# A change to a kernel

A Trainium2 kernel in raw Bass. Each change is traced through the code before it is run; then its result is given, and at the end why.

## The inputs

From the reference program:

~~~python
D_MODEL = 1024
BATCH = 1
SEQ = 256
DEPTH = 1
DEC_BATCH = 1
DEC_SEQ = 64
PAST_LEN = 128
CHUNK = 64
A_HEADS = 8
A_DK = 128
A_DV = 128
D_A = A_HEADS * A_DK
D_B = D_MODEL // 2
CONV_K = 31
N_EXPERTS = 16
N_GROUPS = 4
EXP_PER_GROUP = N_EXPERTS // N_GROUPS
TOP_K = 2
D_FF = D_MODEL
MASK_SCORE = -1.0e4
N_IN = 4 * D_A + 2 * D_B + 2 * D_MODEL
SPLITS = [D_A, 2 * D_A, 3 * D_A, 4 * D_A, 4 * D_A + D_B, 4 * D_A + 2 * D_B,
          4 * D_A + 2 * D_B + D_MODEL]
DN_ALPHA = (2 * DEPTH) ** 0.25
DN_BETA = (8 * DEPTH) ** -0.25
LN_EPS = 1e-5
kernel_name = "hgrn2_conformer_gated_moe_stream_step"
_drawn_inputs = setup_inputs
def setup_inputs(seed: int = 0) -> dict:
    key = jax.random.key(seed)
    ks = jax.random.split(key, 32)
    n = lambda i, s: jax.random.normal(ks[i], s, jnp.float32)
    return {
        "x_prompt": n(0, (BATCH, SEQ, D_MODEL)),
        "x_sample": n(1, (DEC_BATCH, DEC_SEQ, D_MODEL)),
        "state_hgrn": 0.3 * n(2, (DEPTH, DEC_BATCH, A_HEADS, A_DK, A_DV)),
        "state_conv": 0.5 * n(3, (DEPTH, DEC_BATCH, CONV_K - 1, D_B)),
        "ln_in_g": 1.0 + 0.05 * n(4, (D_MODEL,)),
        "ln_in_b": 0.05 * n(5, (D_MODEL,)),
        "w_in": n(6, (DEPTH, D_MODEL, N_IN)) * D_MODEL ** -0.5,
        "lb_logits": 0.5 * n(7, (DEPTH, D_A)),
        "hg_norm_g": 1.0 + 0.05 * n(8, (DEPTH, A_DV)),
        "w_o_a": n(9, (DEPTH, D_A, D_MODEL)) * (D_A ** -0.5 * DN_BETA),
        "conv_w": n(10, (DEPTH, CONV_K, D_B)) * CONV_K ** -0.5,
        "conv_b": 0.02 * n(11, (DEPTH, D_B)),
        "cn_g": 1.0 + 0.05 * n(12, (DEPTH, D_B)),
        "cn_b": 0.05 * n(13, (DEPTH, D_B)),
        "w_o_b": n(14, (DEPTH, D_B, D_MODEL)) * (D_B ** -0.5 * DN_BETA),
        "w_out": n(15, (DEPTH, D_MODEL, D_MODEL)) * (D_MODEL ** -0.5 * DN_BETA),
        "ln1_g": 1.0 + 0.05 * n(16, (DEPTH, D_MODEL)),
        "ln1_b": 0.05 * n(17, (DEPTH, D_MODEL)),
        "w_router": n(18, (D_MODEL, N_EXPERTS)) * D_MODEL ** -0.5,
        "router_bias": 0.01 * n(19, (N_EXPERTS,)),
        "w_gate_e": n(20, (DEPTH, N_EXPERTS, D_MODEL, D_FF)) * D_MODEL ** -0.5,
        "w_up_e": n(21, (DEPTH, N_EXPERTS, D_MODEL, D_FF)) * D_MODEL ** -0.5,
        "w_down_e": n(22, (DEPTH, N_EXPERTS, D_FF, D_MODEL)) * (D_FF ** -0.5 * DN_BETA),
        "ln2_g": 1.0 + 0.05 * n(23, (DEPTH, D_MODEL)),
        "ln2_b": 0.05 * n(24, (DEPTH, D_MODEL)),
    }
def setup_inputs(seed=0):
    import zlib
    import numpy as np
    out = dict(_drawn_inputs(seed))
    spreads = {}
    factors = {'state_hgrn': 6.875, 'hg_norm_g': 4.051, 'conv_b': 4.279, 'cn_g': 4.054, 'cn_b': 3.331}
    for name, (base, spread) in spreads.items():
        noise = np.random.default_rng([zlib.crc32(name.encode()), seed]).standard_normal(out[name].shape)
        drawn = base * np.exp(spread * noise) if base else spread * noise
        out[name] = __import__('jax').numpy.asarray(drawn.astype(out[name].dtype))
    for name, factor in factors.items():
        out[name] = (out[name] * factor).astype(out[name].dtype)
    return out
~~~

## The kernel

This version passes the check below. Parts that the changes do not touch are left out, as marked.

~~~python
from contextlib import ExitStack
import concourse.bass as bass
from concourse import mybir
F32 = mybir.dt.float32
F32R = mybir.dt.float32r
BF16 = mybir.dt.bfloat16
I32 = mybir.dt.int32
ALU = mybir.AluOpType
ACT = mybir.ActivationFunctionType
AX_X = mybir.AxisListType.X
P = 128
D = 1024
KT = D // P
SEQ, DEC = 256, 64
T = SEQ + DEC
HEADS = 8
DB = 512
CT = DB // P
TAPS = 31
HALO = TAPS - 1
UW = HALO + SEQ + HALO + DEC
CW = UW - HALO
NE = 16
GR = 4
CAP = 64
PAIRS = NE // 2
# ... lines 27 to 34 left out
ALPHA = 2.0 ** 0.25
QSCALE = float(P) ** -0.5
MASK_SCORE = -1.0e4
TILES = [(0, 128), (128, 128), (256, 64)]
LV = [64, 32, 16, 8, 4, 2, 1]
BLK = 64
LW = 7 * BLK
LEVEL_BANKS = [4, 5, 2]
NG = 12
XO = [0] + [256 + i * T for i in range(6)]
# ... lines 45 to 51 stand in the diff
    c = np.zeros((P, CWID), np.float32)
    c[:, 0:P] = np.eye(P)
    c[:, COFF["reset"]:COFF["reset"] + T] = 1.0
    for t0, _ in TILES:
        c[:, COFF["reset"] + t0] = 0.0
    c[:, COFF["tri"]:COFF["tri"] + P] = np.triu(np.ones((P, P)), 1)
    c[:, COFF["i64"]:COFF["i64"] + CAP] = np.arange(1, CAP + 1)
    c[:, COFF["i16"]:COFF["i16"] + NE] = np.arange(NE)
    c[:, COFF["i4"]:COFF["i4"] + GR] = np.arange(GR)
# ... lines 61 to 63 left out
    return c, np.stack(m, 1).reshape(P, LW).astype(np.float32)
X_COPIES = ("T1", "T3", "L0", "L1", "T6", "L2", "L3", "L4", "L5", "L6", "L7")
ORDER = [2, 0, 1]
X1_BANKS = [6, 7, 4, 5, 0, 1]
LOGIT_BANKS = [6, 7, 4]
# ... lines 69 to 72 left out
class Chain:
# ... lines 74 to 77 left out
    def __call__(self, ins):
        self.n += 1
        ins.then_inc(self.sem, 1)
# ... lines 81 to 83 left out
def signal(eng, ins, sem, value):
    ins.then_inc(sem, 1)
    eng.wait_ge(sem, value)
def build(nc, a, o):
    with ExitStack() as ctx:
        def sb(name, shape, dt=F32):
            return ctx.enter_context(nc.sbuf_tensor(name, shape, dt))
        def sem(name):
            return ctx.enter_context(nc.semaphore(name))
        with ExitStack() as early:
            x_at, w_at = 8 * D, 16 * D
            split_t, split_x, _, split_w = (early.enter_context(nc.sbuf_tensor(name, [P, n], F32R)) for name, n in (
                ("split_t", x_at), ("split_x", 2 * KT * T), ("split_gap", w_at - x_at - 2 * KT * T), ("split_w", 8 * D)))
        ring = sb("ring", [P, RING, 2, 4, D])
        wring = ring[:, :, :, :, :].rearrange("p g b k n -> p (g b k n)").rearrange("p (g m k n) -> p g m k n", g=SLOTS, m=2, k=2)
        QN = D // 4
# ... lines 100 to 102 left out
        cst = sb("cst", [P, CWID])
        ones_t = sb("ones", [P, P])
        ones = ones_t[:, :]
        xT = sb("xT", [P, KT, T])
        mid = sb("mid", [P, KT * T + CT * CW + 4 * P])
# ... lines 108 to 117 stand in the diff
        utail = sb("utail", [P, CT, 2, HALO])
        stats = sb("stats", [P, 3, 2, 6])
        mv = sb("mv", [P, 3, 2])
        rstd3 = sb("rstd3", [P, 3])
        shift0 = sb("shift0", [P, 1])
        one1 = sb("one1", [P, 1])
        eps1 = sb("eps1", [P, 1])
        AR = 15824
        OUT_AT = 9024
        with ExitStack() as early:
            mix_r = early.enter_context(nc.sbuf_tensor("mix_r", [P, 2 * KT * T], F32R))
            _, out_hi, _, one_r, out_lo = (early.enter_context(nc.sbuf_tensor(name, [P, n], F32R)) for name, n in (
                ("mix_gap", OUT_AT - 2 * KT * T), ("out_hi", D), ("pick_gap", 768), ("one_r", 384), ("out_lo", D)))
        ar = sb("ar", [P, AR])
        ps = ctx.enter_context(nc.psum_tensor("ps", [P, 8, 512], F32))
        def carve(first, *sizes):
            out, at = [], first
            for n in sizes:
                out.append(ar[:, at:at + n])
                at += n
            assert at <= AR, at
            return out
# ... lines 140 to 143 left out
        i16 = cst[:, COFF["i16"]:COFF["i16"] + NE]
        i4 = cst[:, COFF["i4"]:COFF["i4"] + GR]
        x0f, _, maskf = carve(0, 3 * D, 2 * D + DB + P, LW)
        x0 = x0f.rearrange("p (t n) -> p t n", t=3)
        ucf, sgu_f, acc, alI = carve(9100, CT * UW, 2 * T, CW, P)
        uc = ucf.rearrange("p (b n) -> p b n", b=CT)
        sgu = sgu_f.rearrange("p (b n) -> p b n", b=2)
        (hq, hk, hV, he, hw, hls, hb, heb, hqeb, hkde, hkT, hAM, hAS, hSA, hosq, hrs, hebl, _, hSst, hSo) = carve(
            0, 2 * T, 2 * T, 384, T, T, T, T, T, T, T, 384, 3 * LW, 384, P, T, T, 4, 892, 2 * P, 2 * P)
        two = lambda v: v.rearrange("p (b n) -> p b n", b=2)
        hq, hk, hSst, hSo, hebl = two(hq), two(hk), two(hSst), two(hSo), two(hebl)
# ... lines 155 to 162 stand in the diff
        sgb = sgbf.rearrange("p (k n) -> p k n", k=KT)
        sgl = carve(2 * KT * T, KT * T)[0].rearrange("p (k n) -> p k n", k=KT)
        t12 = t12f.rearrange("p (b n) -> p b n", b=2)
# ... lines 166 to 172 stand in the diff
        g2 = mid[:, 3 * D:4 * D]
        x1T = xT
        b2, yaccf, _, _, L16, S16, Z16, M16, N16, O1, O2, GT16, PS6, G3, G4, rt, cur0, cnt, cnti, eXT0, eh, spare, ehT, eos, ePm, _, low_at, gs, cur1, _, n0, n1, n2, half_at = carve(
            0, D, 3 * D, KT * NE, NE, *[48] * 8, 72, 24, 24, 144, 12, 20, 8, KT * P, D, D, KT * P, D, 768, 384, D, 2, 12, 2, D, D, D, 512)
# ... lines 177 to 181 left out
        APART = 3 * D + 512
        apart = [carve(AR - APART, APART)[0], xT_flat[:, 2 * KT * P:2 * KT * P + 512]]
# ... lines 184 to 186 left out
        oneT, hiF, gs = one_r[:, :].rearrange("p (t n) -> p t n", t=3), out_hi[:, :].bitcast(F32), gs[:, 0:1]
        wrt = wrt.rearrange("p (k n) -> p k n", k=KT)
        L16, S16, Z16, M16, N16, O1, O2, GT16 = (v.rearrange("p (t n) -> p t n", t=3) for v in (L16, S16, Z16, M16, N16, O1, O2, GT16))
        PS6 = PS6.rearrange("p (m s) -> p m s", s=6)
        G3 = G3.rearrange("p (t g) -> p t g", t=6)
        G4 = G4.rearrange("p (t g) -> p t g", t=6)
# ... lines 193 to 195 left out
        stats4 = carve(4 * D + KT * NE + NE + 3 * NE, 72)[0].rearrange("p (t c s) -> p t c s", t=3, c=4)
        const_in, ident_in, params_in = (sem(n) for n in ("const_in", "ident_in", "params_in"))
        wf_in, wq_in = sem("wf_in"), sem("wq_in")
        x_in = [sem(f"x_in{t}") for t in range(3)]
        setup_done, dve_step, act_step = sem("setup_done"), sem("dve_step"), sem("act_step")
        var0, rstd0, x0_mid, x0_ready, x0T_done = (sem(n) for n in ("var0", "rstd0", "x0_mid", "x0_ready", "x0T_done"))
        wu_in = [sem(f"wu_in{c}") for c in range(CT)]
# ... lines 203 to 220 left out
        norm_in, router_in = (sem(n) for n in ("norm_in", "router_in"))
        mix_done, var1, rstd1, x1_ready, x1T_done, x1T_sb = (sem(n) for n in ("mix_done", "var1", "rstd1", "x1_ready", "x1T_done", "x1T_sb"))
# ... lines 223 to 225 left out
        logit_done, route_step, lexp_ready, pos_done, routed = (
            sem(n) for n in ("logit_done", "route_step", "lexp_ready", "pos_done", "routed"))
# ... lines 228 to 237 left out
        place, before, turn = {}, {}, {}
# ... lines 239 to 257 left out
        SLOT, PC = 8 * D, D
        xhF, xh = parts(split_x, 0, KT * T)
        _, xl = parts(split_x, KT * T, KT * T)
        whF, wh = parts(split_w, 0, 3 * PC)
        _, wl = parts(split_w, 3 * PC, 3 * PC)
# ... lines 263 to 291 left out
        def _(sp):
# ... lines 293 to 319 left out
            def load_apart(g, h):
                cut = slice(0, APART) if h == 0 else slice(APART, 4 * D)
                sp.dma_start(apart[h], source(g)[:, cut]).then_inc(group_in[place[g]], 16)
# ... lines 323 to 330 left out
            def load_extra(x, blocks):
                for j in blocks:
                    sp.dma_start(extra[x][j], source(EXTRA[x])[:, j * D:(j + 1) * D]).then_inc(extra_in, 16)
# ... lines 334 to 342 left out
            sp.dma_start(maskf, a["masks"]).then_inc(const_in, 16)
            sp.wait_ge(x0T_done, KT)
            for b in range(2):
# ... lines 346 to 351 stand in the diff
                    sp.wait_ge(h["v_done"], 2 * i + b - 1)
                    load_head(i, b)
                    sp.wait_ge(h["so_ready"], 2 * i + b - 1)
# ... lines 355 to 383 left out
            sp.dma_start(gb1[:, 0, :], bcast(a["ln1_g"][0], D)).then_inc(norm_in, 16)
            sp.dma_start(gb1[:, 1, :], bcast(a["ln1_b"][0], D)).then_inc(norm_in, 16)
# ... lines 386 to 388 left out
            for t in range(2):
                sp.dma_start(x1[:, t, :], xp[t]).then_inc(x_in[t], 16)
            sp.wait_ge(yb_done, 8)
# ... lines 392 to 398 stand in the diff
            sp.wait_ge(mix_done, 3)
            load_place(0)
            load_place(4)
            sp.wait_ge(mix_done, 4)
            load_place(1)
# ... lines 404 to 420 stand in the diff
            for g in range(PAIRS * PARTS - 4, PAIRS * PARTS):
                sp.wait_ge(e["group_used"], before[g] + 1)
# ... lines 423 to 440 left out
            for t, (t0, c) in enumerate(TILES):
                sp.wait_ge(y_ready, t + 1)
                dst = o["y_prompt"][0, t0:t0 + c] if t < 2 else o["y_sample"][0]
# ... lines 444 to 446 left out
        def _(pe):
            def mm(out, lhsT, rhs, start, stop):
                return pe.matmul(out, lhsT, rhs, start=start, stop=stop)
            pe.wait_ge(ident_in, 16)
            for t, (ready, value) in enumerate(((x0_mid, 2), (x0_ready, 1), (x0_ready, 2))):
                t0, n = TILES[t]
# ... lines 453 to 480 left out
            def cur_q(i, b, first):
                pe.wait_ge(wlo_ready, 2 * (2 * i + b) + 2)
                if not first:
                    pe.wait_ge(h["q_sb"], 2 * i + b)
                project(1, piece(wh, 1), piece(wl, 1)).then_inc(h["q_done"], 1)
            def value_tile(b, t):
                t0, n = TILES[t]
# ... lines 488 to 548 left out
            def rms(i, b, bank=3):
                n1 = 2 * i + b
                pe.wait_ge(h["q_sb" if bank == 1 else "v_sb"], n1 + 2)
                pe.wait_ge(h["osq_ready"], n1 + 1)
                mm(ps[:, bank, 0:T], ones, hosq, True, True).then_inc(h["rms_done"], 1)
# ... lines 554 to 580 left out
                project(U_BANKS[c][0], u_hi[c % 2][0][1], u_lo[c % 2][0][1])
            def conv_gate(c):
                pe.wait_ge(ulo_ready, 2 * c + 2)
# ... lines 584 to 589 stand in the diff
            pe.wait_ge(h["rstd_ready"], 7)
            conv_gate(0)
            prev_states(3, 1)
# ... lines 593 to 599 left out
            mm(ps[:, 4, 0:T], ones, hosq, True, True).then_inc(h["rms_done"], 1)
# ... lines 601 to 621 left out
            def square_sums():
                pe.wait_ge(csum_ready, 2)
                mm(ps[:, 7, 0:CW], ones, csq[:, 0, :], True, True).then_inc(cstat_done, 1)
# ... lines 625 to 640 left out
            mm(ps[:, 6, 0:CW], ones, csum, True, True).then_inc(cstat_done, 1)
# ... lines 642 to 647 left out
            for d in range(KT):
# ... lines 649 to 652 left out
                for k in range(CT):
                    last = mm(ps[:, OB_BANKS[d % 4], 0:T], sob[k][:, d * P:d * P + P], cn[:, k, :], k == 0, k == CT - 1)
                last.then_inc(yb_done, 1)
            def x1_features(pos, hf):
                t0, n = TILES[ORDER[pos]]
                pe.wait_ge(x1_ready, pos + 1 + (hf if pos == 2 else 0))
# ... lines 659 to 671 stand in the diff
            def tail_T(s, bank):
                pe.wait_ge(crs_ready, 1)
                for c in range(CT):
                    last = pe.transpose(ps[0:HALO, bank, c * P:c * P + P], utail[:, c, s, :], ident)
                last.then_inc(tailT_done, 1)
            def mix_step(out, t, hf, k):
                t0, n = TILES[t]
                mm(out, mh[:, k, t0:t0 + n], so_hi[:, hf, k, :], k == 0, False)
                mm(out, mh[:, k, t0:t0 + n], so_lo[:, hf, k, :], False, False)
                return mm(out, ml[:, k, t0:t0 + n], so_hi[:, hf, k, :], False, k == KT - 1)
# ... lines 682 to 692 left out
            for k in range(KT):
# ... lines 694 to 698 left out
                if k == 1:
                    pe.wait_ge(mix_high, KT + 1)
                    mm(ps[0:64, 4, :], ident[64:128, 64:128], moved[64:128, :], True, True).then_inc(mix_done, 1)
            last.then_inc(mix_done, 1)
            for hf in range(2):
                for k in range(KT):
                    last = mix_step(ps[:, 2 + hf, :], 1, hf, k)
# ... lines 706 to 711 stand in the diff
                if hf == 0:
                    last.then_inc(mix_done, 1)
# ... lines 714 to 729 stand in the diff
            mm(ps[:, 0, 2 * NE:3 * NE], ones, rt[:, 1, 1, :], False, True).then_inc(pos_done, 1)
            for s in range(3):
                n = TILES[s][1]
                last = mm(ps[:, 1, 0:NE], ones[0:n, :], rt[0:n, 1, s, :], s == 0, s == 2)
            last.then_inc(pos_done, 1)
            keep_busy(1)
            def weights(g, late, m, kk, cut):
                if late is not None:
                    return wring[:, g % SLOTS, m, kk, cut]
                if g in place and place[g] < SLOTS:
                    return wring[:, place[g], m, kk, cut]
                if g in EXTRA:
                    return extra[EXTRA.index(g)][2 * m + kk][:, cut]
                at = (2 * m + kk) * D + cut.start
                return apart[0][:, at:at + 512] if at < APART else apart[1]
            def both(bank, lhs, g, late=None):
                for kk in range(2):
                    k = 2 * (g % 4) + kk
                    for hf in range(2):
                        for m in range(2):
                            last = mm(ps[64 * m:64 * m + 64, bank + hf, :], lhs[:, k, 64 * m:64 * m + 64],
                                      weights(g, late, m, kk, slice(hf * 512, hf * 512 + 512)), k == 0, k == KT - 1)
                return last
            def group(g, late=None):
                if late is not None:
                    pe.wait_ge(group_in[g % SLOTS], 16 * (2 * PARTS // SLOTS) * late + 16 * (used[g % SLOTS] + g // SLOTS) + 16)
# ... lines 756 to 768 left out
            def gate(n, b, late=None):
                for q in range(4):
# ... lines 771 to 776 left out
                    both(0, eXT[b], g, late).then_inc(e["group_used"], 1)
            def up(n, b, late=None):
                for q in range(4, 8):
# ... lines 780 to 783 left out
                    both(2, eXT[b], g, late).then_inc(e["group_used"], 1)
# ... lines 785 to 797 left out
            def down(n, b, late=None):
                pe.wait_ge(e["ehT_a"], n + 1)
                pe.wait_ge(e["ehT_b"], n + 1)
                for q in range(8, 12):
                    g = PARTS * (n if late is None else b) + q
                    group(g, late)
                    both(6, ehT, g, late).then_inc(e["group_used"], 1)
            def scatter(n, t, late=0):
                if t == 0:
                    pe.wait_ge(e["eos_ready"], n + 1 + 3 * late)
                    pe.wait_ge(e["eos_low"], n + 1 + 3 * late)
                    pe.wait_ge(e["eGT_sb"], n + 1)
                for hf in range(2):
                        j = 2 * t + hf
                        if j >= 2:
                            pe.wait_ge(e["y_added"], 6 * n + j - 1 + 6 * late)
# ... lines 814 to 861 left out
            def last_sums():
                pe.wait_ge(e["eGT_sb"], PAIRS)
                pe.wait_ge(e["gs_ready"], PAIRS)
                for t, (_, n) in enumerate(TILES):
# ... lines 866 to 888 left out
            def first_gather(k):
                for t in range(3):
                    last = mm(ps[:, 4 + k // 2, (k % 2) * P:(k % 2) * P + P], x1[:, t, k * P:k * P + P], ePm[0][:, t, :], t == 0, t == 2)
                if k % 2:
                    last.then_inc(e["eXT_done"], 1)
            def first_gate(g):
# ... lines 895 to 900 stand in the diff
            pe.wait_ge(e["eXT_a"], 1)
            first_gate(0)
# ... lines 903 to 926 left out
                        for b in range(2):
                            late_pair(PAIRS // 2 * r + i + PAIRS // 2, PAIRS // 2 * r + i, b)
# ... lines 929 to 935 stand in the diff
                value = before + (t if pos is None else pos) + 1
                act.wait_ge(var, value)
                ch(act.activation(rstd3[:, t:t + 1], mv[:, t, 1:2], ACT.Ln, bias=eps1[:, :]))
                signal(act, act.activation(rstd3[:, t:t + 1], rstd3[:, t:t + 1], ACT.Exp, scale=-0.5), ready, value)
            def copy_features(pos, hf):
                t0, n = TILES[ORDER[pos]]
                act.wait_ge(x1T_done, 2 * pos + hf + 1)
                src = ps[:, X1_BANKS[2 * pos + hf], :].rearrange("p (k n) -> p k n", k=4)[:, :, 0:n]
                signal(act, act.activation(x1T[:, 4 * hf:4 * hf + 4, t0:t0 + n], src, ACT.Copy), x1T_sb, 2 * pos + hf + 1)
            def out_high(j):
                signal(act, act.activation(split_t[:, j * D:(j + 1) * D], so[:, j * D:(j + 1) * D], ACT.Copy), wo_high, j + 1)
            cc = Chain(act, h["hc_act"], 6)
            pc = Chain(act, h["hp_act"], 1)
            def w_high(i, b, q, first=False):
# ... lines 950 to 955 left out
                signal(act, act.activation(piece(wh, q), sh[:, b, q].rearrange("p k n -> p (k n)"), ACT.Copy), whi_ready, 2 * n + q + 1)
            def u_high(c, q):
# ... lines 958 to 964 left out
                signal(act, act.activation(u_hi[c % 2][q][1], su[:, c, q].rearrange("p k n -> p (k n)"), ACT.Copy), uhi_ready, 2 * c + q + 1)
# ... lines 966 to 978 left out
            act.wait_ge(params_in, 16)
# ... lines 980 to 1055 left out
            def prev_square(i, b, first):
                n = 2 * i + b
                act.wait_ge(h["o_done"], n + 1)
                if not first:
                    act.wait_ge(h["rms_done"], n)
# ... lines 1061 to 1066 left out
            def pprev_rms(i, b, bank=3):
                n = 2 * i + b
                act.wait_ge(h["rms_done"], n + 1)
# ... lines 1070 to 1103 left out
            head_turn((0, 1), (1, 0), (0, 0), None, first_prev=True)
            with act.Fori(1, 3) as i:
                head_turn((i, 0), (i, 1), (i - 1, 1), (i - 1, 0))
# ... lines 1107 to 1112 stand in the diff
            def conv_gate(i, b):
                n = 2 * i + b
                act.wait_ge(u_done, n + 1)
# ... lines 1116 to 1168 left out
            step(act.activation(crs, ps[:, 7, 0:CW], ACT.Ln, bias=eps1[:, :], scale=1.0 / DB))
            signal(act, act.activation(crs, crs, ACT.Exp, scale=-0.5), crs_ready, 1)
            act.preload_act_table_set("silu_and_others")
            act.wait_ge(cz_ready, 1)
            for c in range(CT):
                for s, (dst, src) in enumerate(((slice(0, SEQ), slice(0, SEQ)), (slice(SEQ, T), slice(SEQ + HALO, CW)))):
                    signal(act, act.activation(cn[:, c, dst], cT[:, c, src], ACT.Silu, scale=vt[:, c, 32:33], bias=vt[:, c, 33:34]), cn_ready, 2 * c + s + 1)
# ... lines 1176 to 1178 left out
            for d in range(KT):
                act.wait_ge(mb_ready, d + 1)
                signal(act, act.activation(mh[:, d, 0:SEQ], mT[:, d, 0:SEQ], ACT.Copy), mix_high, d + 1)
            act.wait_ge(mix_halves, 2 * KT)
# ... lines 1183 to 1194 stand in the diff
            for s in range(2):
                act.wait_ge(tailT_done, s + 1)
                step(act.activation(ncv[0:HALO, s, :], ps[0:HALO, (5, 2)[s], :], ACT.Copy))
                act.dma_start(o[("new_conv_prompt", "new_conv_sample")[s]][0, 0], ncv[0:HALO, s, :]).then_inc(h["so_stored"], 16)
            def gather_copy(n, b):
                act.wait_ge(e["eXT_done"], 2 * n + 3)
                signal(act, act.activation(eXT[b][:, 0:4, :], ps[:, 4, :].rearrange("p (k n) -> p k n", k=4), ACT.Copy), e["eXT_a"], n + 2)
# ... lines 1202 to 1204 left out
            def hidden_copy(n):
                act.wait_ge(e["ehT_done"], n + 1)
                signal(act, act.activation(ehT[:, 0:4, :], ps[:, 0, :].rearrange("p (k n) -> p k n", k=4), ACT.Copy), e["ehT_a"], n + 1)
                act.wait_ge(e["eGT_done"], n + 1)
                signal(act, act.activation(one_r[:, 0:T], ps[:, 2, 0:T], ACT.Copy), e["eGT_sb"], n + 1)
            def last_hidden_copy(n):
                act.wait_ge(e["half_ehT"], 1)
                signal(act, act.activation(ehT[:, 0:4, :], ps[:, 0, :].rearrange("p (k n) -> p k n", k=4), ACT.Copy), e["ehT_a"], n + 1)
                act.wait_ge(e["eGT_done"], n + 1)
                signal(act, act.activation(one_r[:, 0:T], ps[:, 4, 0:T], ACT.Copy), e["eGT_sb"], n + 1)
            def down_copy(n, late=0):
                act.wait_ge(e["group_used"], PARTS * n + 12)
                act.wait_ge(e["gs_ready"], n + 1)
                signal(act, act.activation(out_hi[:, :], ps[:, 6:8, :].rearrange("p b n -> p (b n)"), ACT.Copy, scale=gs), e["eos_ready"], n + 1 + 3 * late)
            def last_copy(c):
                act.wait_ge(e["group_used"], PARTS * (PAIRS - 1) + 9 + c)
                act.wait_ge(e["gs_ready"], PAIRS)
                signal(act, act.activation(out_hi[:, c * QN:c * QN + QN], ps[:, 6 + c % 2, 0:QN], ACT.Copy, scale=gs), e["eos_ready"], PAIRS + c)
# ... lines 1223 to 1274 left out
        def _(pool):
# ... lines 1276 to 1280 left out
            def key_decay(i, b):
# ... lines 1282 to 1284 left out
                for lv, hs in enumerate(LV):
# ... lines 1286 to 1288 left out
                    ins = pool.tensor_tensor(xv, bv[:, :, hs - 1:hs].to_broadcast([P, w // (2 * hs), hs]), bv[:, :, 0:hs], ALU.subtract)
# ... lines 1290 to 1292 left out
            def key_side(i, b):
# ... lines 1294 to 1296 left out
                for lv, hs in enumerate(LV):
# ... lines 1298 to 1300 left out
                    ins = pool.tensor_tensor(xv, xv, kv, ALU.mult)
                    if lv < 6:
                        cc(ins)
                signal(pool, ins, h["xk_ready"], n + 1)
                cc.end()
            def level_sums(i, b, first):
# ... lines 1307 to 1311 left out
                pc(pool.tensor_tensor(hAM[:, :, 0:2 * BLK], hAM[:, :, 0:2 * BLK], hAM[:, :, 2 * BLK:4 * BLK], ALU.add))
                signal(pool, pool.tensor_tensor(hAS[BLK:P, 0:2, BLK:P], hAM[BLK:P, 0:2, 0:BLK], hAM[BLK:P, 0:2, BLK:2 * BLK], ALU.add), h["as_ready"], 2 * n + 1)
                signal(pool, pool.tensor_tensor(hAS[0:BLK, :, 0:BLK], hAM[0:BLK, :, 0:BLK], hAM[0:BLK, :, BLK:2 * BLK], ALU.add), h["as_ready"], 2 * n + 2)
                pc.end()
            def head_turn(cur, prev, first_prev=False):
                if cur:
                    key_decay(*cur)
                if prev:
                    level_sums(*prev, first_prev)
                if cur:
# ... lines 1322 to 1327 stand in the diff
            head_turn(None, (3, 1))
            pool.wait_ge(tlo_ready, 2 * NG)
            for c in range(1, CT):
                pool.wait_ge(conv_done, c + 1)
                ins = pool.tensor_tensor(csum, cT[:, 0, :] if c == 1 else csum, cT[:, c, :], ALU.add)
                if c < CT - 1:
                    signal(pool, ins, h["hc_pool"], 12 * HEADS + c)
            ins.then_inc(csum_ready, 1)
        @block.vector
        def _(dve):
# ... lines 1338 to 1340 left out
            step(dve.memset(mv[:, :, :], 1.0))
            step(dve.memset(ones, 1.0))
            signal(dve, dve.memset(uc[:, :, 0:HALO], 0.0), setup_done, 1)
            def norm_stats(halves, t, n, ch):
                for hf in range(2):
                    ch(dve.bn_stats(stats[0:n, t, hf, :], halves[hf]))
            def norm_gain(dst, src, t, n, g, ch):
                ch(dve.scalar_tensor_tensor(dst, src, mv[0:n, t, 0:1], g, ALU.subtract, ALU.mult))
            def norm_offset(dst, t, n, b, rstd, ready, before=0):
                dve.wait_ge(rstd, before + t + 1)
                signal(dve, dve.scalar_tensor_tensor(dst, dst, rstd3[0:n, t:t + 1], b, ALU.mult, ALU.add), ready, before + t + 1)
            def stats0(t, n, halves):
                for hf in halves:
                    step(dve.bn_stats(stats[0:n, t, hf, :], x0[0:n, t, hf * 512:hf * 512 + 512]))
            def mean0(t, n):
                signal(dve, dve.bn_aggr(mv[0:n, t, :], stats[0:n, t, :, :].rearrange("p s n -> p (s n)")), var0, t + 1)
# ... lines 1357 to 1373 left out
            dve.wait_ge(params_in, 16)
# ... lines 1375 to 1414 left out
            def level_decay(i, b):
                n = 2 * i + b
                for lv, hs in enumerate(LV):
# ... lines 1418 to 1420 left out
                    ins = dve.tensor_tensor(xv[:, :, hs:2 * hs], bv[:, :, hs:2 * hs], bv[:, :, hs - 1:hs].to_broadcast([P, w // (2 * hs), hs]), ALU.subtract)
# ... lines 1422 to 1424 left out
            def query_side(i, b):
                n = 2 * i + b
                dve.wait_ge(h["E_ready"], n + 1)
                dve.wait_ge(h["q_sb"], n + 1)
                for lv, hs in enumerate(LV):
# ... lines 1430 to 1432 left out
                    ins = dve.tensor_tensor(xv, xv, qv, ALU.mult)
# ... lines 1434 to 1577 left out
            for c in range(CT):
                ins = dve.tensor_tensor(cT[:, c, :], cT[:, c, :], crs, ALU.subtract)
# ... lines 1580 to 1585 left out
            for c in range(1, CT):
                ins = dve.tensor_tensor(csq[:, 0, :], csq[:, 0, :], csq[:, c, :], ALU.add)
                if c < CT - 1:
                    step(ins)
            ins.then_inc(csum_ready, 1)
            recurrent(5)
            dve.wait_ge(crs_ready, 1)
            for c in range(CT):
                ins = dve.tensor_tensor(cT[:, c, :], cT[:, c, :], crs, ALU.mult)
                if c < CT - 1:
                    step(ins)
            signal(dve, ins, cz_ready, 1)
            recurrent(6)
            recurrent(7)
            step(dve.tensor_scalar(alI, ident, ALPHA, None, ALU.mult))
            def mix_low(d):
                dve.wait_ge(mix_high, d + 1)
                signal(dve, dve.tensor_tensor(ml[:, d, 0:SEQ], mT[:, d, 0:SEQ], mhF[:, d, 0:SEQ], ALU.subtract), mix_low_ready, d + 1)
            for d in range(KT):
                dve.wait_ge(yb_done, d + 1)
                step(dve.tensor_tensor(t12[:, d % 2, :], ps[:, OB_BANKS[d % 4], 0:T], sgb[:, d, :], ALU.mult))
                signal(dve, dve.tensor_tensor(mT[:, d, :], mT[:, d, :], t12[:, d % 2, :], ALU.add), mb_ready, d + 1)
# ... lines 1608 to 1610 left out
            def out_low(k):
                dve.wait_ge(mix_halves, 2 * k + 2)
                signal(dve, dve.tensor_tensor(so_lo[:, :, k, :], so_k[:, :, k, :], soH_k[:, :, k, :], ALU.subtract), wo_low, k + 1)
# ... lines 1614 to 1616 left out
            def mix_banks(pos):
                return ((4, 5), (0, 1), (2, 3))[pos]
            def input_again(pos):
                t = ORDER[pos]
                dve.wait_ge(x_in[t], 32)
                dve.wait_ge(ident_in, 48)
                step(dve.scalar_tensor_tensor(x1[:, t, :], x1[:, t, :], mv[:, t, 0:1], gb_in[:, 0, :], ALU.subtract, ALU.mult))
                step(dve.scalar_tensor_tensor(x1[:, t, :], x1[:, t, :], rstd3[:, t:t + 1], gb_in[:, 1, :], ALU.mult, ALU.add))
# ... lines 1625 to 1631 stand in the diff
                src = x1[0:n, t, hf * 512:hf * 512 + 512] if pos else ps[0:n, mix_banks(pos)[hf], :]
                step(dve.bn_stats(stats[0:n, t, hf, :], src))
            def mean1(pos):
                t = ORDER[pos]
                n = TILES[t][1]
                signal(dve, dve.bn_aggr(mv[0:n, t, :], stats[0:n, t, :, :].rearrange("p s n -> p (s n)")), var1, pos + 1)
            def apply1(pos):
                t = ORDER[pos]
                n, first = TILES[t][1], mix_banks(pos)[0]
# ... lines 1641 to 1652 stand in the diff
            stats1(0, 0)
            stats1(0, 1)
            mean1(0)
# ... lines 1656 to 1659 left out
            stats1(1, 0)
            add_input(1, 1)
            stats1(1, 1)
# ... lines 1663 to 1668 stand in the diff
            dve.wait_ge(mix_done, 4)
# ... lines 1670 to 1685 stand in the diff
                return v.rearrange("p (t o) -> p t o", o=1).to_broadcast(w3)
            def bi(v):
                return v.rearrange("p (o n) -> p o n", o=1).to_broadcast(w3)
            step(dve.tensor_reduce(mx, L16, AX_X, ALU.max))
            signal(dve, dve.tensor_tensor(L16, L16, b3(mx), ALU.subtract), route_step, 1)
            dve.wait_ge(lexp_ready, 1)
# ... lines 1692 to 1698 stand in the diff
                return v.rearrange("p a (s o) -> p a s o", o=1).to_broadcast([P, 3 * GR, 2, 2])
            def pair_high(v):
                return v.rearrange("p a (o s) -> p a o s", o=1).to_broadcast([P, 3 * GR, 2, 2])
            step(dve.tensor_tensor(PS6[:, :, 0:4].rearrange("p a (i j) -> p a i j", i=2), pair_low(zg[:, :, 0:2]), pair_high(zg[:, :, 2:4]), ALU.add))
            step(dve.tensor_tensor(PS6[:, :, 4:6], zg[:, :, 0:4:2], zg[:, :, 1:4:2], ALU.add))
            gsc, gone = G3[:, 0:3, :], G3[:, 3:6, :]
            step(dve.tensor_reduce(gsc.rearrange("p t g -> p (t g)"), PS6, AX_X, ALU.max))
            def first_best(score, one, restart, n, count):
                wide = [P, 3, n]
                bb = lambda v: v.rearrange("p (t o) -> p t o", o=1).to_broadcast(wide)
# ... lines 1709 to 1711 left out
                step(dve.tensor_tensor_scan(flat3(count), flat3(restart), flat3(one), 0.0, ALU.mult, ALU.add))
                step(dve.scalar_tensor_tensor(one, count, 1.0, one, ALU.is_equal, ALU.mult))
            first_best(gsc, gone, G4[:, 3:6, :], GR, G4[:, 0:3, :])
            def by_group(v):
                return v.rearrange("p t (g o) -> p (t g) o", o=1).to_broadcast([P, 3 * GR, NE // GR])
            mg = M16.rearrange("p t (g s) -> p (t g) s", g=GR)
            step(dve.tensor_tensor(mg, zg, by_group(gone), ALU.mult))
            step(dve.tensor_scalar(G4[:, 0:3, :], gone, -MASK_SCORE, MASK_SCORE, ALU.mult, ALU.add))
            step(dve.tensor_tensor(mg, mg, by_group(G4[:, 0:3, :]), ALU.add))
            first_best(M16, O1, N16, NE, GT16)
            step(dve.scalar_tensor_tensor(M16, O1, -1.0e9, M16, ALU.mult, ALU.add))
            first_best(M16, O2, N16, NE, GT16)
            signal(dve, dve.tensor_tensor(rt[:, 1], O1, O2, ALU.add), route_step, 2)
# ... lines 1725 to 1730 stand in the diff
                dve.wait_ge(pos_done, 2)
                step(dve.tensor_reduce(cnt[:, 4:5], ps[:, 1, 0:NE], AX_X, ALU.max))
                step(dve.tensor_scalar(cnt[:, 5:6], cnt[:, 4:5], float(CAP), None, ALU.is_gt))
                signal(dve, dve.tensor_copy(flag, cnt[:, 5:6]), routed, 1)
            pk = Chain(dve, e["pick_step"], 1)
            def slot_of(v):
                return v.rearrange("p t (m o) -> p t m o", o=1).to_broadcast([P, 3, 2, CAP])
            slots_wide = i64.rearrange("p (a b n) -> p a b n", a=1, b=1).to_broadcast([P, 3, 2, CAP])
# ... lines 1739 to 1754 left out
            def low_outputs(n, late=0):
                dve.wait_ge(e["eos_ready"], n + 1 + 3 * late)
                signal(dve, dve.scalar_tensor_tensor(out_lo[:, :], ps[:, 6:8, :].rearrange("p b n -> p (b n)"), gs, hiF, ALU.mult, ALU.subtract), e["eos_low"], n + 1 + 3 * late)
            def last_low(c):
                cut = slice(c * QN, c * QN + QN)
# ... lines 1760 to 1768 left out
            def last_hidden(n):
                for hf in range(2):
                    cut = slice(hf * 512, hf * 512 + 512)
# ... lines 1772 to 1777 left out
            def add_outputs(n, late=0):
                for t, (_, c) in enumerate(TILES):
                    for hf in range(2):
                        j = 2 * t + hf
                        dve.wait_ge(e["y_done"], 6 * n + j + 1 + 6 * late)
# ... lines 1783 to 1864 left out
            with dve.If(more != 0):
                for t in range(3):
                    signal(dve, dve.tensor_copy(yacc[0:TILES[t][1], t, 3 * QN:D], last_sum(t)), e["y_added"], 6 * (PAIRS - 1) + 10 + t)
                with dve.Fori(1, ROUNDS) as r:
                    dve.tensor_scalar(rt[:, 0], rt[:, 0], float(-CAP), None, ALU.add).then_inc(h["round"], 1)
# ... lines 1870 to 1878 left out
_SMALL = ["ln_in_g", "ln_in_b", "lb_logits", "hg_norm_g", "conv_w", "conv_b", "cn_g", "cn_b", "state_conv"]
_INS = ["x_prompt", "x_sample", "state_hgrn", "state_conv", "ln_in_g", "ln_in_b", "w_in", "lb_logits", "hg_norm_g", "w_o_a",
        "conv_w", "conv_b", "cn_g", "cn_b", "w_o_b", "w_out", "ln1_g", "ln1_b", "w_router", "router_bias", "w_gate_e",
        "w_up_e", "w_down_e", "ln2_g", "ln2_b"]
_OUTS = [("y_prompt", (1, SEQ, D)), ("y_sample", (1, DEC, D)), ("new_hgrn_prompt", (1, 1, HEADS, P, P)), ("new_conv_prompt", (1, 1, HALO, DB)),
         ("new_hgrn_sample", (1, 1, HEADS, P, P)), ("new_conv_sample", (1, 1, HALO, DB))]
def kernel(**inputs):
# ... lines 1886 to 1890 left out
    given = {n: _np.ascontiguousarray(inputs[n]) for n in _INS}
    given["consts"], given["masks"] = shape_constants()
    for n in ("w_in", "w_o_a"):
        w = given[n][0]
        given[n] = _np.ascontiguousarray(w.reshape(KT, P, -1, P).transpose(2, 1, 0, 3)).reshape(-1, P, KT * P)
    given["w_out"] = _np.ascontiguousarray(given["w_out"][0].reshape(KT, P, 2, D // 2).transpose(1, 2, 0, 3)).reshape(P, KT * D)
    given["w_down_end"] = _np.ascontiguousarray(given["w_down_e"][0, NE - 2:].reshape(2, 2, 4, P, 4, D // 4).transpose(4, 3, 1, 0, 2, 5)).reshape(4, P, 4 * D)
    for n in ("w_gate_e", "w_up_e", "w_down_e"):
        given[n] = _np.ascontiguousarray(given[n][0].reshape(PAIRS, 2, 4, 2, P, D).transpose(0, 2, 4, 1, 3, 5)).reshape(4 * PAIRS, P, 4 * D)
    small = {n: given.pop(n) for n in _SMALL}
# ... lines 1901 to 1907 stand in the diff
        a[name] = nc.dram_tensor(f"in_{name}", v.shape, mybir.dt.from_np(v.dtype), kind="ExternalInput").ap()
    for name, shape in _OUTS:
        o[name] = nc.dram_tensor(f"out_{name}", shape, F32, kind="ExternalOutput").ap()
    build(nc, a, o)
    r = _run(nc, [arrays], core_ids=[0])
    return tuple(r.results[0][f"out_{name}"] for name, _ in _OUTS)
~~~

## The check

Each version is built for the chip and then run in the instruction-level simulator with its race detector on. The run must end, and the outputs must be finite and agree with the reference within bounds. A version can fail by a data race, a semaphore race, a deadlock, NaN or inf, wrong values, a read of memory that it has not written, or a refusal by the build. The simulator fills memory that was never written with NaN and refuses most reads of bytes that still belong to an earlier tile. The race detector takes semaphore waits and drains, with what follows from them, as order. Queue order serves between TensorE's matmuls and transposes, except in the row-tile case below; on another engine it does not order a compute instruction's write after an earlier compute instruction's read, whatever the distance. It also counts as data races, when nothing orders them, two engines on one PSUM bank and 32-partition quadrant, reads included; two matmuls from different row tiles of one tiling mode into one bank and quadrant; and two Pool instructions in which different Q7 cores both read or both write the same 16 partitions, the cores being counted from each operand's start partition. A wait on an engine's compute instruction covers its earlier compute instructions. Most reads of SBUF or PSUM bytes last written under another tensor's name are refused, padding included.

## Change 1, to the kernel above

~~~diff
--- before.py
+++ after.py
@@ -45,7 +45,7 @@
 XW = 256 + 6 * T
 COFF = {"ident": 0, "reset": 128, "tri": 128 + T, "i64": 256 + T, "i16": 320 + T, "i4": 336 + T}
 CWID = 340 + T
-PV, PH, PG, PB, PARAMS = 0, CT * 64, CT * 64 + 9, CT * 64 + 17, CT * 64 + 25
+PV, PH, PG, PB, PW, PARAMS = 0, CT * 64, CT * 64 + 9, CT * 64 + 17, CT * 64 + 25, CT * 64 + 41
 Q0, F0, V0, G0, UA0, UB0, GA0, GB0 = 0, D, 2 * D, 3 * D, 4 * D, 4 * D + DB, 5 * D, 6 * D
 def shape_constants():
     import numpy as np
@@ -108,10 +108,12 @@
         oT = mid[:, 0:KT * T].rearrange("p (k n) -> p k n", k=KT)
         cT = mid[:, KT * T:KT * T + CT * CW].rearrange("p (c n) -> p c n", c=CT)
         mask = mid[:, KT * T + CT * CW:KT * T + CT * CW + LW // 2].bitcast(BF16)
-        params = sb("params", [P, PARAMS])
+        scale1 = mid[:, KT * T + CT * CW + LW // 2:KT * T + CT * CW + LW // 2 + PARAMS - PW]
+        g_out, b_out = scale1[:, 0:KT], scale1[:, KT:2 * KT]
+        params = sb("params", [P, PW])
         vt = params[:, PV:PH].rearrange("p (c n) -> p c n", c=CT)
         hv = params[:, PH:PG]
-        g_in, b_in = params[:, PG:PB], params[:, PB:PARAMS]
+        g_in, b_in = params[:, PG:PB], params[:, PB:PW]
         lb = sb("lb", [P, 8])
         olb = sb("olb", [P, 8])
         lnolb = sb("lnolb", [P, 8])
@@ -155,8 +157,8 @@
         hV, hkT, hAS, hAM = (v.rearrange("p (b n) -> p b n", b=3) for v in (hV, hkT, hAS, hAM))
         X = [ring[:, 0, b].rearrange("p k n -> p (k n)")[:, 0:XW] for b in range(2)]
         mTf, sgbf, _, t12f, cnf, csq = carve(0, KT * T, KT * T, 2 * T, 2 * T, CT * T, CT * CW)
-        gb1f = carve(7680, 2 * D)[0]
-        ncv = carve(OUT_AT, 2 * DB)[0]
+        gb1f = carve(8000, 2 * D)[0]
+        ncv = carve(6976, 2 * DB)[0]
         crs = acc
         csum = carve(10624, CW)[0]
         mT = mTf.rearrange("p (k n) -> p k n", k=KT)
@@ -166,7 +168,9 @@
         cn = cnf.rearrange("p (c n) -> p c n", c=CT)
         csq = csq.rearrange("p (c n) -> p c n", c=CT)
         ncv = ncv.rearrange("p (s n) -> p s n", s=2)
-        moved, wrt, rb = carve(10760, 512, KT * NE, NE)
+        moved, _, rb = carve(10760, 512, KT * NE, NE)
+        wrt, wgb, gwb = carve(11744, KT * NE, 2 * KT * NE, 2 * NE)
+        wgb = wgb.rearrange("p (k n) -> p k n", k=KT)
         gb1 = gb1f.rearrange("p (g n) -> p g n", g=2)
         gb_in = carve(2 * KT * T, 2 * D)[0].rearrange("p (g n) -> p g n", g=2)
         x1 = mid[:, 0:3 * D].rearrange("p (t n) -> p t n", t=3)
@@ -346,6 +350,8 @@
                 load_state(0, b)
             for k in range(3):
                 sp.dma_start(sob[k], w_ob_k[:, k]).then_inc(wb_in, 16)
+            sp.dma_start(wrt, a["w_router"].rearrange("(k p) n -> p k n", p=P)).then_inc(router_in, 16)
+            sp.dma_start(scale1, a["params"][:, PW:PARAMS]).then_inc(router_in, 16)
             load_apart_first(0)
             with sp.Fori(1, 4) as i:
                 for b in range(2):
@@ -392,7 +398,6 @@
             load_place(3)
             load_place(6)
             sp.wait_ge(mb_ready, 8)
-            sp.dma_start(wrt, a["w_router"].rearrange("(k p) n -> p k n", p=P)).then_inc(router_in, 16)
             sp.dma_start(rb, bcast(a["router_bias"], NE)).then_inc(router_in, 16)
             sp.dma_start(gb_in[:, 0, :], bcast(a["ln_in_rows"][0], D)).then_inc(ident_in, 16)
             sp.dma_start(gb_in[:, 1, :], bcast(a["ln_in_rows"][1], D)).then_inc(ident_in, 16)
@@ -404,17 +409,18 @@
             load_place(5)
             load_extra(1, (0, 1, 2))
             load_extra(2, (0, 1))
-            sp.wait_ge(x1_ready, 4)
+            sp.wait_ge(x1_ready, 5)
             load_extra(0, (0, 1))
-            load_extra(2, (2,))
             sp.wait_ge(logit_done, 3)
             load_extra(0, (3,))
             load_apart_first(1)
             load_extra(2, (3,))
             sp.wait_ge(h["so_stored"], 288)
-            load_extra(1, (3,))
+            load_extra(2, (2,))
             sp.wait_ge(route_step, 2)
             load_extra(0, (2,))
+            sp.wait_ge(x1_ready, 6)
+            load_extra(1, (3,))
             for g in range(PAIRS * PARTS - 4):
                 if g in place and g not in first_ones:
                     load(g)
@@ -584,6 +590,9 @@
                 project(U_BANKS[c][1], u_hi[c % 2][1][1], u_lo[c % 2][1][1]).then_inc(u_done, 1)
             pe.wait_ge(h["ls_ready"], 8)
             conv_value(0)
+            pe.wait_ge(h["q_sb"], 8)
+            for k in range(KT):
+                mm(ps[:, 1, T:T + 2 * NE], ones, wgb[:, k, :], k == 0, k == KT - 1)
             rms(3, 0, 1)
             levels(3, 1, False)
             prev_kT(3, 1, False)
@@ -659,13 +668,14 @@
                 for k in range(4):
                     last = pe.transpose(ps[:, X1_BANKS[2 * pos + hf], k * P:k * P + n], x1[0:n, ORDER[pos], (4 * hf + k) * P:(4 * hf + k + 1) * P], ident[0:n, 0:n])
                 last.then_inc(x1T_done, 1)
-            def logits(pos):
+            def logits(pos, halves=(0, 1)):
                 t0, n = TILES[ORDER[pos]]
-                for k in range(KT):
+                for k in range(4 * halves[0], 4 * halves[-1] + 4):
                     if k % 4 == 0:
                         pe.wait_ge(x1T_sb, 2 * pos + 1 + k // 4)
-                    last = mm(ps[0:n, LOGIT_BANKS[pos], 0:NE], x1T[:, k, t0:t0 + n], wrt[:, k, :], k == 0, k == KT - 1)
-                last.then_inc(logit_done, 1)
+                    last = mm(ps[0:n, LOGIT_BANKS[pos], 0:NE], x1T[:, k, t0:t0 + n], wgb[:, k, 0:NE] if pos == 2 else wrt[:, k, :], k == 0, k == KT - 1)
+                if 1 in halves:
+                    last.then_inc(logit_done, 1)
             def keep_busy(count, bank=3):
                 for _ in range(count):
                     mm(ps[:, bank, :], ident, x1[:, 0, 0:512], True, True)
@@ -706,6 +716,8 @@
                     if hf == 1 and k == 3:
                         x1_features(1, 0)
                         x1_features(1, 1)
+                    if hf == 1 and k == 4:
+                        x1_features(2, 0)
                     if hf == 1 and k == 6:
                         pe.wait_ge(router_in, 32)
                         logits(0)
@@ -714,16 +726,13 @@
                     x1_features(0, 0)
                     x1_features(0, 1)
             last.then_inc(mix_done, 1)
+            logits(2, (0,))
+            x1_features(2, 1)
             logits(1)
+            logits(2, (1,))
             tail_T(0, 5)
-            pe.wait_ge(var1, 3)
-            keep_busy(3)
-            x1_features(2, 0)
             tail_T(1, 2)
-            keep_busy(1)
-            x1_features(2, 1)
-            logits(2)
-            keep_busy(9)
+            keep_busy(7)
             pe.wait_ge(route_step, 2)
             mm(ps[:, 0, 0:3 * NE], tri, rt[:, 1].rearrange("p t n -> p (t n)"), True, False)
             mm(ps[:, 0, NE:3 * NE], ones, rt[:, 1, 0:1, :].to_broadcast([P, 2, NE]), False, False)
@@ -895,6 +904,7 @@
                 group(g)
                 both(0, eXT[0], g).then_inc(e["group_used"], 1)
             pe.wait_ge(e["pick_ready"], 1)
+            pe.wait_ge(x1_ready, 6)
             for k in range(5):
                 first_gather(k)
             pe.wait_ge(routed, 1)
@@ -929,7 +939,7 @@
         @block.scalar
         def _(act):
             step = Chain(act, act_step)
-            act.dma_start(params[:, :], a["params"]).then_inc(params_in, 16)
+            act.dma_start(params[:, :], a["params"][:, 0:PW]).then_inc(params_in, 16)
             act.preload_act_table_set("natural_log_exp_and_others")
             act.wait_ge(setup_done, 1)
             def rstd_of(var, ready, ch, t, before=0, pos=None):
@@ -1107,6 +1117,8 @@
                 head_turn((i, 1), (i + 1, 0), (i, 0), (i - 1, 1))
             head_turn((3, 0), (3, 1), (2, 1), (2, 0))
             head_turn((3, 1), None, (3, 0), (2, 1))
+            act.wait_ge(h["rms_done"], 7)
+            step(act.activation(gwb, ps[:, 1, T:T + 2 * NE], ACT.Copy))
             pprev_rms(3, 0, 1)
             prev_states(3, 1, False)
             prev_cross(3, 1, False)
@@ -1183,12 +1195,10 @@
             signal(act, act.activation(moved[64:128, :], ps[64:128, 5, :], ACT.Copy), mix_high, KT + 1)
             rstd_of(var1, rstd1, step, ORDER[0], pos=0)
             rstd_of(var1, rstd1, step, ORDER[1], pos=1)
-            for pos in range(2):
+            for pos in range(3):
                 copy_features(pos, 0)
                 copy_features(pos, 1)
             rstd_of(var1, rstd1, step, ORDER[2], pos=2)
-            copy_features(2, 0)
-            copy_features(2, 1)
             act.wait_ge(route_step, 1)
             signal(act, act.activation(L16, L16, ACT.Exp), lexp_ready, 1)
             act.wait_ge(x1_ready, 4)
@@ -1322,6 +1332,9 @@
                     key_side(*cur)
             head_turn((0, 0), None)
             head_turn((0, 1), (0, 0), True)
+            pool.wait_ge(router_in, 32)
+            for j, scale in enumerate((g_out, b_out)):
+                pool.tensor_tensor(wgb[:, :, j * NE:j * NE + NE], wrt, scale.rearrange("p (k o) -> p k o", o=1).to_broadcast([P, KT, NE]), ALU.mult)
             with pool.Fori(1, 4) as i:
                 head_turn((i, 0), (i - 1, 1))
                 head_turn((i, 1), (i, 0))
@@ -1625,7 +1638,11 @@
             def add_input(pos, hf):
                 t = ORDER[pos]
                 cut = slice(hf * 512, hf * 512 + 512)
-                step(dve.scalar_tensor_tensor(x1[:, t, cut], x1[:, t, cut], ALPHA, ps[:, mix_banks(pos)[hf], :], ALU.mult, ALU.add))
+                ins = dve.scalar_tensor_tensor(x1[:, t, cut], x1[:, t, cut], ALPHA, ps[:, mix_banks(pos)[hf], :], ALU.mult, ALU.add)
+                if pos == 2:
+                    signal(dve, ins, x1_ready, 3 + hf)
+                else:
+                    step(ins)
             def stats1(pos, hf):
                 t = ORDER[pos]
                 n = TILES[t][1]
@@ -1641,12 +1658,6 @@
                 norm_gain(x1[0:n, t, :], x1[0:n, t, :] if pos else ps[0:n, first:first + 2, :].rearrange("p b n -> p (b n)"), t, n, gb1[0:n, 0, :], step)
                 dve.wait_ge(rstd1, pos + 1)
                 signal(dve, dve.scalar_tensor_tensor(x1[0:n, t, :], x1[0:n, t, :], rstd3[0:n, t:t + 1], gb1[0:n, 1, :], ALU.mult, ALU.add), x1_ready, pos + 1)
-            def apply_half(pos, hf):
-                t = ORDER[pos]
-                n, cut = TILES[t][1], slice(hf * 512, hf * 512 + 512)
-                norm_gain(x1[0:n, t, cut], x1[0:n, t, cut], t, n, gb1[0:n, 0, cut], step)
-                dve.wait_ge(rstd1, pos + 1)
-                signal(dve, dve.scalar_tensor_tensor(x1[0:n, t, cut], x1[0:n, t, cut], rstd3[0:n, t:t + 1], gb1[0:n, 1, cut], ALU.mult, ALU.add), x1_ready, pos + 1 + hf)
             step(dve.memset(x1[DEC:P, 2, :], 0.0))
             dve.wait_ge(norm_in, 32)
             dve.wait_ge(mix_done, 1)
@@ -1663,6 +1674,10 @@
             mean1(1)
             apply1(1)
             input_again(2)
+            step(dve.memset(one_r[:, T:3 * P].bitcast(F32), 0.0))
+            step(dve.memset(L16, 0.0))
+            step(dve.tensor_scalar(N16, i16.rearrange("p (o n) -> p o n", o=1).to_broadcast([P, 3, NE]), 0.0, None, ALU.is_gt))
+            step(dve.tensor_scalar(G4[:, 3:6, :], i4.rearrange("p (o n) -> p o n", o=1).to_broadcast([P, 3, GR]), 0.0, None, ALU.is_gt))
             dve.wait_ge(mix_done, 3)
             add_input(2, 0)
             stats1(2, 0)
@@ -1670,16 +1685,19 @@
             add_input(2, 1)
             stats1(2, 1)
             mean1(2)
-            apply_half(2, 0)
-            apply_half(2, 1)
-            step(dve.memset(one_r[:, T:3 * P].bitcast(F32), 0.0))
-            step(dve.memset(L16, 0.0))
-            step(dve.tensor_scalar(N16, i16.rearrange("p (o n) -> p o n", o=1).to_broadcast([P, 3, NE]), 0.0, None, ALU.is_gt))
-            step(dve.tensor_scalar(G4[:, 3:6, :], i4.rearrange("p (o n) -> p o n", o=1).to_broadcast([P, 3, GR]), 0.0, None, ALU.is_gt))
-            for pos, t in enumerate(ORDER):
+            late = ORDER[2]
+            dve.wait_ge(x1T_done, 6)
+            norm_gain(x1[:, late, :], x1[:, late, :], late, P, gb1[:, 0, :], lambda ins: signal(dve, ins, x1_ready, 5))
+            for pos in range(2):
+                t = ORDER[pos]
                 n = TILES[t][1]
                 dve.wait_ge(logit_done, pos + 1)
                 step(dve.tensor_copy(L16[0:n, t, :], ps[0:n, LOGIT_BANKS[pos], 0:NE]))
+            dve.wait_ge(rstd1, 3)
+            step(dve.tensor_tensor(cnt[:, 8:9], mv[:, late, 0:1], rstd3[:, late:late + 1], ALU.mult))
+            step(dve.scalar_tensor_tensor(gwb[:, 0:NE], gwb[:, 0:NE], cnt[:, 8:9], gwb[:, NE:2 * NE], ALU.mult, ALU.subtract))
+            dve.wait_ge(logit_done, 3)
+            step(dve.scalar_tensor_tensor(L16[:, late, :], ps[:, LOGIT_BANKS[2], 0:NE], rstd3[:, late:late + 1], gwb[:, 0:NE], ALU.mult, ALU.subtract))
             mx = cnt[:, 0:3]
             w3 = [P, 3, NE]
             def b3(v):
@@ -1692,7 +1710,7 @@
             step(dve.tensor_reduce(mx, L16, AX_X, ALU.add))
             step(dve.reciprocal(mx, mx))
             step(dve.tensor_tensor(S16, L16, b3(mx), ALU.mult))
-            dve.wait_ge(router_in, 32)
+            dve.wait_ge(router_in, 48)
             step(dve.tensor_tensor(Z16, S16, bi(rb), ALU.add))
             zg = Z16.rearrange("p t (g s) -> p (t g) s", g=GR)
             def pair_low(v):
@@ -1725,6 +1743,7 @@
             step(dve.tensor_tensor(O1, O1, O2, ALU.add))
             step(dve.tensor_tensor(GT16, O1, S16, ALU.mult))
             step(dve.tensor_reduce(mx, GT16, AX_X, ALU.add))
+            signal(dve, dve.scalar_tensor_tensor(x1[:, late, :], x1[:, late, :], rstd3[:, late:late + 1], gb1[:, 1, :], ALU.mult, ALU.add), x1_ready, 6)
             dve.wait_ge(pos_done, 1)
             step(dve.scalar_tensor_tensor(rt[:, 0], ps[:, 0, 0:3 * NE].rearrange("p (t n) -> p t n", t=3), 1.0, rt[:, 1], ALU.add, ALU.mult))
             def count():
@@ -1901,7 +1920,8 @@
     rows = _np.concatenate([small["conv_w"][0], small["conv_b"], small["cn_g"], small["cn_b"], small["state_conv"][0, 0]], 0)
     given["params"] = _np.ascontiguousarray(_np.concatenate([
         rows.reshape(64, CT, P).transpose(2, 1, 0).reshape(P, CT * 64), small["lb_logits"].reshape(8, P).T, small["hg_norm_g"].reshape(1, P).T,
-        small["ln_in_g"].reshape(KT, P).T, small["ln_in_b"].reshape(KT, P).T], 1))
+        small["ln_in_g"].reshape(KT, P).T, small["ln_in_b"].reshape(KT, P).T,
+        given["ln1_g"].reshape(KT, P).T, given["ln1_b"].reshape(KT, P).T], 1))
     given["ln_in_rows"] = _np.ascontiguousarray(_np.stack([small["ln_in_g"].reshape(D), small["ln_in_b"].reshape(D)]))
     for name, v in given.items():
         arrays[f"in_{name}"] = v
~~~

### Trace

1. The diff, hunk by hunk.
- Constants: `PW` = 281 and `PARAMS` = 297.
- `mid`: `scale1` takes columns 4184:4200, and `params` is `PW` wide.
- `gb1f` moves 7680→8000, and `ncv` moves 9024→6976.
- `wrt` moves to 11744, with new `wgb` (256) and `gwb` (32); `rb` stays at 11400.
- SP: `wrt` and `scale1` load early on `router_in`, `rb` becomes the third load, and the `load_extra` blocks are reordered behind `x1_ready` 5 and 6.
- PE: ones×`wgb` goes into bank 1 columns 320:352, `logits` is split in halves, `x1_features(2, 0)` sits inside the mix loop, and there is a wait on `x1_ready` 6.
- ACT: a `gwb` copy, and `rstd_of` for pos 2 after the copies.
- Pool: two products into `wgb`.
- DVE: `add_input(2, ·)` signals `x1_ready` 3 and 4, `apply_half` goes, the four routing set-ups move before `dve.wait_ge(mix_done, 3)`, and the late logits are corrected.
- Host: two more parameter groups.

2. Parameters. The host columns are 256+8+1+8+8 = 281, plus 8+8 = 297. `params` takes 0:281 and `scale1` takes 281:297. `ln1_g` of (1,1024) reshapes to (8,128) and its transpose is [128,8]. The shapes agree.

3. Formula. With S = Σ g·w and B = Σ b·w, `gwb` becomes S·mean·rstd − B, and `L16` becomes raw·rstd − that. This equals the logits of the normalised row. `late` is tile 1 with n = 128, so full partitions are legal.

4. `wgb`. Pool waits `router_in` 32, which is both loads in full. `rb` is issued only after `mb_ready` 8, which follows from Pool's later head work, so it cannot help to meet the 32. DVE's wait becomes 48. The Pool operands are SBUF tensors starting at partition 0, so the cores agree. PE's head work needs the later `xk_ready` signals, which cover the Pool products; the exact PE waits are left out.

5. Bank 1. `pe.wait_ge(h["q_sb"], 8)` is the same wait that `rms(3, 0, 1)` makes for that bank. The new group closes at k = 7. The rms matmul's start then clears bits but not data, as the Trainium skill's PSUM page states, so columns 320:352 survive. ACT copies after `rms_done` 7, before the `rstd_ready` 7 on which PE waits. DVE reads `gwb` after `rstd1` 3, a later ACT signal.

6. Last tile on PE. At hf = 1, k = 4, `x1_features(2, 0)` waits `x1_ready` 3, given by `add_input(2, 0)` after `mix_done` 3, which PE gave at the end of hf = 0. There is no cycle. Features go to banks 0 and 1, late logits to bank 4 after `x1T_sb` 5, and `logits(1)` to bank 7, so the open group keeps its bits. `norm_gain` waits `x1T_done` 6 before it overwrites `x1`. The gather waits `x1_ready` 6.

7. Moved buffers. `ncv` 6976:8000 overlaps `gb_in` 5120:7168. ACT writes it after `act.wait_ge(x1_ready, 4)`, and `input_again(2)` precedes that signal on DVE, so it is ordered. `gb1` 8000:10048 now equals `ehT` plus `eos`; the bias half is held to `x1_ready` 6, and the list of `extra` addresses is left out.

8. The set-ups moved before `mix_done` 3. At that point PE may still be mixing tile 1. Which bytes are written? `mix_r` is 5120 words at the base of `ar`: its neighbours `out_hi` at 9024 and `gb_in` at 5120 fit this. It is the size of `mh` plus `ml`, each [P, 8, 320]. The routing carve gives 1024+3072+128+16 = 4240 for `L16`. `N16` is at 4432:4480, `PS6` at 4624, `G3` at 4696, and `G4` at 4720:4744.

9. The offsets inside rows of 320 tell which tokens these are.
- `L16` 4240:4288 is row 13, tokens 80:128. That is tile 0, read before `mix_done` 2.
- `N16` 4432:4480 is row 13, tokens 272:320. That is tile 2, finished earlier.
- `one_r[:, T:3 * P]` is 11136:11200, inside `moved`, whose matmul ended by an earlier `mix_done`.
- `G4[:, 3:6, :]` is 4732:4744. Row 14 starts at 4480, so these are tokens 252:264.

Tokens 252:256 belong to tile 1. Row 14 is k = 6 of the second half (the `parts` line for `mix_r` is left out, but any order of rows 320 long gives the same tokens).

10. Who reads them? `mix_step(ps[:, 2 + hf, :], 1, hf, k)` reads `mh` and `ml` at 128:256 for k = 0..7, once with hf = 0 and again with hf = 1. Row 14 is therefore read in both passes. Does anything hold DVE's `tensor_scalar(G4[:, 3:6, :], …)` back? Before it come `apply1(1)`, with `rstd1` 2 from ACT, and `input_again(2)`, with `x_in` and `ident_in`. ACT's `rstd_of` for pos 1 precedes `copy_features` and needs only `var1`. None of these waits names a point in PE's tile-1 loop; the first that does is `dve.wait_ge(mix_done, 3)`, which now comes after the write, and even it covers only hf = 0.

11. The two passes. With hf = 0, PE's row-14 read and DVE's write are unordered on any schedule, since different engines synchronise only through semaphores. With hf = 1, PE passes k = 4 only after `x1_ready` 3, later than the write in DVE's order. So at k = 6 it reads four tokens replaced by the 0/1 restart pattern, and those bytes were last written under `ar` while being read under `mix_r`. That read would be refused or give a wrong mix.

12. Weighing. Steps 2 to 7 close on printed lines, apart from the left-out ones named there. The `G4` write is a fault on every schedule. Its unordered clash with the hf = 0 pass is met when the write lands, earlier than the hf = 1 read, so a data race in SBUF is the expected first failure, with the refused read as the next candidate.

Verdict before the run: it fails with a data race (chance of passing: 5 in 100).

### Result

The version failed with a data race.

~~~text
RaceCondition: Single-core race (core 0)
WRITE(ar) without proper synchronization with prior op READ(mix_r) which is PE instruction #1959, but this WRITE is only synchronized with PE instructions through #1939.
Prior Instruction I-1992 :  PE Matmult out=[dt.float32@ps_set+1024:[[4096, 128], [1, 512]]] in=[dt.float32r@split_w_set+3072:[[8192, 128], [1, 512]], dt.float32r@mix_r_set+4608:[[5120, 128], [1, 128]]] start_tensor_calc=False stop_tensor_calc=False tile_size=(128, 128) tile_position=(0, 0) 
Current Instruction I-6831 : DVE TensorScalarPtr wait:S[dve_step]>=48 out=[dt.float32@ar_set+4732:[[15824, 128], [1, 12]]] in=[dt.float32@cst_set+656:[[660, 128], [0, 3], [1, 4]], 0] op0=AluOpType.is_gt reverse0=False op1=AluOpType.bypass reverse1=False apply_transpose=False is_tensor_scalar_addr=False is_scalar_tensor_tensor=False is_tensor_tensor_scan=False negate_second_output=False  update:S[dve_step]++1
~~~

## Trying a fix

Steps 8 to 11 found this fault: the DVE write `ar+4732`, 12 words, is `G4[:, 3:6, :]`; PE #1959 reads `mix_r+4608`, row 14 from token 128, into bank 2, the hf = 0 pass. The write must follow both passes, hence `mix_done` 4.

~~~diff
--- before.py
+++ after.py
@@ -1678,5 +1678,4 @@
             step(dve.memset(L16, 0.0))
             step(dve.tensor_scalar(N16, i16.rearrange("p (o n) -> p o n", o=1).to_broadcast([P, 3, NE]), 0.0, None, ALU.is_gt))
-            step(dve.tensor_scalar(G4[:, 3:6, :], i4.rearrange("p (o n) -> p o n", o=1).to_broadcast([P, 3, GR]), 0.0, None, ALU.is_gt))
             dve.wait_ge(mix_done, 3)
             add_input(2, 0)
@@ -1686,4 +1685,5 @@
             stats1(2, 1)
             mean1(2)
+            step(dve.tensor_scalar(G4[:, 3:6, :], i4.rearrange("p (o n) -> p o n", o=1).to_broadcast([P, 3, GR]), 0.0, None, ALU.is_gt))
             late = ORDER[2]
             dve.wait_ge(x1T_done, 6)
~~~

`dve.wait_ge(mix_done, 4)` now stands before the write and covers PE's last tile-1 matmul, so neither pass is touched. `first_best` reads the pattern much later, and the count of `dve_step` stays the same. `L16` and `N16` stay early: their words are tokens 80:128 and 272:320, outside tile 1. The remaining risk is a fault after the mix that this race hid, such as an early `load_extra` into a moved buffer, whose addresses are left out. Chance of passing: 80 in 100.

The patched version passed the check.

The pass confirms that the `G4` write was the fault and that no other fault that the check finds hid behind it; the patched version was not run on a chip. The patch cures the fault: the write now follows both passes, with no wait added. It gives up the overlap of this one set-up with tile 1's mixing; the other three stay early. Free words outside `mix_r` for the pattern would also serve.

## Why change 1 failed

The rule is in the check and in the Trainium skill's page "Trainium Architecture — The Big Picture": engines are ordered only through semaphores. Before change 1 this set-up stood after `dve.wait_ge(mix_done, 4)`, the end of tile 1's mixing, and that wait protected it.

A chip would be harmed: the hf = 1 read would take 0, 1, 1, 1 in place of four tokens' data. That effect on the outputs was not run.

The trace in hindsight. Steps 8 to 11 decided it: the address sum, the row of 320 and the missing PE wait all agree with the message.

Step 8 inferred the extent of `mh` and `ml`, and step 9 their row order, around the left-out `parts` line; the printed `mix_r` offset fits both. Steps 4 and 7 rested on left-out PE waits and `extra` addresses. Step 5 rested on the left-out `rstd_ready` signal of `pprev_rms`, which step 12 wrongly counts among the printed lines. The patched version keeps the `wgb`, `gwb`, `ncv` and `x1_ready` edits and the other three early set-ups, so the check accepts them.

The second fault named in step 11, the overwritten read with hf = 1, is absent from the patched version, since the write there follows `mix_done` 4.

To carry over. When set-up writes are hoisted above a semaphore wait, compute each destination's words in the shared arena and compare them with every operand that another engine may still be reading or writing until that wait. Here one of four hoisted writes clashed, by four words.
